# A change to a kernel

A Trainium2 kernel in raw Bass. Each change is traced through the code before it is run; then its result is given, and at the end why.

## The inputs

From the reference program:

~~~python
D_MODEL = 1024
BATCH = 1
SEQ = 1024
DEPTH = 1
CHUNK = 64
POOL_WINDOWS = (2, 4, 8, 16)
POOL_GROUP = 64
D_POOL = POOL_GROUP * len(POOL_WINDOWS)
N_HEADS = 8
HEAD_DIM = 64
D_ATTN = N_HEADS * HEAD_DIM
N_PREV_CHUNKS = 8
BAND = (N_PREV_CHUNKS + 1) * CHUNK
REL_CLIP = 128
N_REL = 2 * REL_CLIP + 1
D_CONV = 256
CONV_WIDTH = 31
D_FF = 4 * D_MODEL
N_BRANCH = 3
IN_SIZES = (D_POOL, D_ATTN, D_ATTN, D_ATTN, 2 * D_CONV, N_BRANCH * D_MODEL)
IN_SPLITS = tuple(int(v) for v in np.cumsum(IN_SIZES)[:-1])
D_IN = int(sum(IN_SIZES))
ALPHA = (2.0 * DEPTH) ** 0.25
BETA = (8.0 * DEPTH) ** -0.25
LN_EPS = 1e-5
NEG_INF = -1e30
kernel_name = "hybrid_chunk_causal_pool_attn_conv_block"
_drawn_inputs = setup_inputs
def setup_inputs(seed: int = 0) -> dict:
    key = jax.random.key(seed)
    ks = jax.random.split(key, 26)
    L, D = DEPTH, D_MODEL
    def nrm(k, shape, scale):
        return jax.random.normal(k, shape, jnp.float32) * scale
    return {
        'x': nrm(ks[0], (BATCH, SEQ, D), 1.0),
        'c': nrm(ks[1], (BATCH, D), 1.0),
        'w_ada': nrm(ks[2], (L, D, 6 * D), 0.5 * D ** -0.5),
        'b_ada': nrm(ks[3], (L, 6 * D), 0.02),
        'w_in': nrm(ks[4], (L, D, D_IN), D ** -0.5),
        'b_gate': nrm(ks[5], (L, N_BRANCH * D), 0.1),
        'w_pool': nrm(ks[6], (L, len(POOL_WINDOWS), POOL_GROUP, POOL_GROUP), POOL_GROUP ** -0.5),
        'pool_scale': 1.0 + nrm(ks[7], (L, D_POOL), 0.1),
        'rel_bias': nrm(ks[8], (L, N_HEADS, N_REL), 0.1),
        'conv_w': nrm(ks[9], (L, CONV_WIDTH, D_CONV), CONV_WIDTH ** -0.5),
        'conv_b': nrm(ks[10], (L, D_CONV), 0.02),
        'conv_ln_g': 1.0 + nrm(ks[11], (L, D_CONV), 0.05),
        'conv_ln_b': nrm(ks[12], (L, D_CONV), 0.02),
        'w_br_pool': nrm(ks[13], (L, D_POOL, D), BETA * D_POOL ** -0.5),
        'w_br_attn': nrm(ks[14], (L, D_ATTN, D), BETA * D_ATTN ** -0.5),
        'w_br_conv': nrm(ks[15], (L, D_CONV, D), BETA * D_CONV ** -0.5),
        'w_o': nrm(ks[16], (L, D, D), BETA * D ** -0.5),
        'ln_mix_g': 1.0 + nrm(ks[17], (L, D), 0.05),
        'ln_mix_b': nrm(ks[18], (L, D), 0.02),
        'w_ff1': nrm(ks[19], (L, D, D_FF), D ** -0.5),
        'b_ff1': nrm(ks[20], (L, D_FF), 0.02),
        'w_ff2': nrm(ks[21], (L, D_FF, D), BETA * D_FF ** -0.5),
        'b_ff2': nrm(ks[22], (L, D), 0.02),
        'ln_ff_g': 1.0 + nrm(ks[23], (L, D), 0.05),
        'ln_ff_b': nrm(ks[24], (L, D), 0.02),
    }
def setup_inputs(seed=0):
    import zlib
    import numpy as np
    out = dict(_drawn_inputs(seed))
    spreads = {}
    factors = {'b_ada': 3.627,
     'b_gate': 8.0,
     'pool_scale': 8.0,
     'rel_bias': 31.624,
     'conv_b': 8.0,
     'conv_ln_g': 34.385,
     'conv_ln_b': 64.0,
     'w_br_attn': 3.407,
     'ln_mix_b': 2.924,
     'b_ff1': 8.0,
     'b_ff2': 8.0,
     'ln_ff_b': 2.849}
    for name, (base, spread) in spreads.items():
        noise = np.random.default_rng([zlib.crc32(name.encode()), seed]).standard_normal(out[name].shape)
        drawn = base * np.exp(spread * noise) if base else spread * noise
        out[name] = __import__('jax').numpy.asarray(drawn.astype(out[name].dtype))
    for name, factor in factors.items():
        out[name] = (out[name] * factor).astype(out[name].dtype)
    return out
~~~

## The kernel

This version passes the check below. Parts that the changes do not touch are left out, as marked.

~~~python
import concourse.bass as bass
from concourse import mybir
from contextlib import ExitStack
SEQ = 1024
D = 1024
P = 128
KT = D // P
ST = SEQ // P
HALF = 512
D_POOL, D_ATTN, D_CONV = 256, 512, 256
CHUNK, N_PREV = 64, 8
HEADS, HEAD_DIM = 8, 64
PAIRS = HEADS // 2
# ... lines 14 to 28 left out
R_CONVB, R_CLNG, R_CLNB, R_PSC = 104, 106, 108, 110
ROWS_A, ROWS_C = 112, 2 * TAPS
N_P1 = 6
N_GATE0 = N_P1 + 3 * PAIRS
N_FF0 = N_GATE0 + 4 * KT
# ... lines 34 to 43 left out
STEPS = 2 * ST
PROJ = 3 * 2 * KT * 3
PER_STEP = PROJ // STEPS
EARLY = 2
N_SENT = ST - 2
# ... lines 49 to 55 stand in the diff
                w_ff1, b_ff1, w_ff2, b_ff2, ln_ff_g, ln_ff_b, out):
    f32, f32r = mybir.dt.float32, mybir.dt.float32r
    ALU, ACT = mybir.AluOpType, mybir.ActivationFunctionType
    KB = 1024
    base = (nc.sbuf_base + 63) // 64 * 64
    top = nc.sbuf_usable_end
    def at(name, shape, dt, offset):
        size = 4
        for n in shape[1:]:
            size *= n
        assert base + offset + size <= top, (name, base + offset + size - top)
        return nc.alloc_sbuf_tensor_at(name, shape, dt, offset=base + offset)
    act_hi = at("act_hi", [P, KT, SEQ], f32r, 0)
    act_lo = at("act_lo", [P, KT, SEQ], f32r, 32 * KB)
    mid = at("mid", [P, KT, SEQ], f32, 64 * KB)
# ... lines 71 to 73 left out
    X = 120 * KB
# ... lines 75 to 87 left out
    bias_rev = [at(f"bias_rev{i}", [P, BAND], f32, X + 64 * KB + 4 * BAND * i) for i in range(2)]
    probs = [at(f"probs{i}", [P, PADDED], f32, X + 68 * KB + 512 + 2560 * i) for i in range(2)]
    pt_hi = at("pt_hi", [P, BAND_BLOCKS, 2, P], f32r, X + 73 * KB + 512)
    pt_lo = at("pt_lo", [P, BAND_BLOCKS, 2, P], f32r, X + 78 * KB + 512)
    PAD = TAPS - 1
    h_pad = at("h_pad", [P, 2, PAD + SEQ], f32, X + 83 * KB + 512)
    ada_row = [h_pad[0:1, i // 2, PAD + i % 2 * HALF:PAD + (i % 2 + 1) * HALF] for i in range(4)]
    z_pool = mid[:, 0:2, :]
    w_pool_bd = at("w_pool_bd", [P, 2, P], f32, X + 92 * KB)
    sq = at("sq", [P, 2, SEQ], f32, X + 64 * KB)
    conv_sig = [at(f"conv_sig{i}", [P, SEQ], f32, X + (84 + 4 * i) * KB) for i in range(2)]
    conv_std = conv_sig[1]
    conv_sum = conv_sig[0]
    br_hi = at("br_hi", [P, KT, SEQ], f32r, X)
    br_lo = at("br_lo", [P, KT, SEQ], f32r, X + 32 * KB)
    gate_z = [at(f"gate_z{i}", [P, SEQ], f32, X + (92 + 4 * i) * KB) for i in range(2)]
    gate = [at(f"gate{i}", [P, SEQ], f32, X + (72 + 4 * i) * KB) for i in range(3)]
# ... lines 105 to 115 left out
    t1_raw, t4_raw, t3_raw, t2_raw = (at(n, [P, ST // 2, KT // 2, P], f32, X + (48 - 8 * i) * KB)
                                      for i, n in enumerate(("t1_raw", "t4_raw", "t3_raw", "t2_raw")))
# ... lines 118 to 125 left out
    p1_copy, u2, u3, u4 = (at(n, [P, HALF], f32, X + (48 + 2 * i) * KB)
                           for i, n in enumerate(("p1_copy", "u2", "u3", "u4")))
# ... lines 128 to 131 left out
    tw_rows = [at(f"tw_rows{i}", [P, 4, HALF], f32, offset) for i, offset in enumerate((X + 64 * KB, 88 * KB))]
# ... lines 133 to 143 left out
    q1, q2, q4 = (at(n, [P, 4, HALF], f32, X + (40 + 8 * i) * KB) for i, n in enumerate(("q1", "q2", "q4")))
# ... lines 145 to 154 left out
    cols = little("cols", [P, ROWS_A + ROWS_C])
# ... lines 156 to 189 left out
        pair, part = divmod(n - N_P1, 3)
# ... lines 191 to 193 left out
    with ExitStack() as ctx:
        ps = ctx.enter_context(nc.psum_tensor("ps", [P, 8, HALF], f32))
# ... lines 196 to 205 left out
        pool_w_in, rel_in, scratch_stored = sem("pool_w_in"), sem("rel_in"), sem("scratch_stored")
# ... lines 207 to 220 left out
        glu_sig_done, glu_done, zp_done, pooled_done = (
            sem("glu_sig_done"), sem("glu_done"), sem("zp_done"), sem("pooled_done"))
        h_done, half_hi, h_free = sem("h_done"), sem("half_hi"), [sem(f"h_free{i}") for i in range(2)]
        vt_done, vt_hi, vt_free = sem("vt_done"), sem("vt_hi"), sem("vt_free")
        scores_done, biased, exp_done, probs_done = (
            sem("scores_done"), sem("biased"), sem("exp_done"), sem("probs_done"))
        pt_done, pt_hi_done, pt_lo_done = sem("pt_done"), sem("pt_hi_done"), sem("pt_lo_done")
        pv_done, o_copied = sem("pv_done"), sem("o_copied")
        q_zeroed, conv_w_done, gate_in = sem("q_zeroed"), sem("conv_w_done"), sem("gate_in")
        means_summed = sem("means_summed")
        pm_done, pm_scaled, tap_done = sem("pm_done"), sem("pm_scaled"), sem("tap_done")
        csum_done, centred, squared, cvar_read = (
            sem("csum_done"), sem("centred"), sem("squared"), sem("cvar_read"))
# ... lines 234 to 237 left out
        g_done, sig_done, y_done, y_used, merged_step = (
            sem("g_done"), sem("sig_done"), sem("y_done"), sem("y_used"), sem("merged_step"))
# ... lines 240 to 329 left out
        def _(sp):
# ... lines 331 to 335 left out
            def load_ada(i):
                if 3 <= i < 7:
                    sp.wait_ge(reduced, ROW_ORDER.index(i - 3) + 1)
                elif i >= 7:
# ... lines 340 to 347 left out
            def load_x(tiles):
                for i in tiles:
                    sp.dma_start(mid[:, i, :], x_rows[i]).then_inc(x_in[i], 16)
            load_ada(0)
            load_x(range(2))
            for row, n, src in ((R_ADA, 48, b_ada), (R_GATE, 24, b_gate), (R_FF1, 32, b_ff1), (R_CONVB, 2, conv_b),
                                (R_CLNG, 2, conv_ln_g), (R_CLNB, 2, conv_ln_b), (R_PSC, 2, pool_scale)):
# ... lines 355 to 368 left out
            sp.dma_start(rel_dram, rel_ext[:, :]).then_inc(scratch_stored, 16)
# ... lines 370 to 372 left out
            def load_bias(pair):
                if pair >= 2:
                    sp.wait_ge(biased, STEPS * (pair - 1))
# ... lines 376 to 379 left out
            sp.wait_ge(scratch_stored, 16)
            load_bias(0)
            load_bias(1)
            load_block(9)
            for n in range(10, N_GATE0 + 3):
                if n == 12:
                    sp.wait_ge(gates_done, 4)
                    for i, t in enumerate((gate_mix, gate_ff)):
                        sp.dma_start(gate_dram[i:i + 1, :], t[0:1, :]).then_inc(scratch_stored, 16)
                if n == 14:
                    sp.wait_ge(consts_done, 6)
                    for g in range(4):
                        lo = 64 * (g % 2)
                        sp.dma_start(w_pool_bd[lo:lo + 64, g // 2, lo:lo + 64], w_pool[0, g]).then_inc(pool_w_in, 16)
                if n == N_P1 + 10:
                    load_bias(2)
                if n == N_GATE0 + 1:
# ... lines 397 to 401 left out
            sp.wait_ge(w_lo_done, N_GATE0 + 2)
            load_branches((N_GATE0 + 3) % 2, 0)
            with sp.Fori(2, KT) as j_next:
                j = j_next - 1
                first = [sp.snap(j * P + (C_GATE + b * D)) for b in range(3)]
                cut = [sp.snap(j * 4 + (N_GATE0 + b - 1)) for b in range(4)]
                for b in range(4):
# ... lines 409 to 411 left out
                    slot = (N_GATE0 + b) % 2
# ... lines 413 to 438 left out
            sp.wait_ge(scratch_stored, 48)
            for i, t in enumerate((gate_mix, gate_ff)):
# ... lines 441 to 444 left out
            for i in range(ST):
                sp.wait_ge(mg_lo_done, min(KT + i, 2 * LAST + 1))
                sp.dma_start(mid[:, i, :], x_rows[i]).then_inc(x_in[i], 16)
# ... lines 448 to 474 left out
            def spill(t):
                sp.wait_ge(res_done, t + 1)
                sp.dma_start(resid_rows[t], mid[:, t, :]).then_inc(spilled if t < ST - 1 else spilled_end, 16)
# ... lines 478 to 552 left out
        def _(pool):
# ... lines 554 to 564 left out
            for i, cs in enumerate((slice(BAND, PADDED), slice(0, PADDED - BAND))):
# ... lines 566 to 569 left out
            for g, window in enumerate((2, 4, 8, 16)):
# ... lines 571 to 578 left out
            def window_means(c, totals):
# ... lines 580 to 584 left out
                for rows, total in zip(halves, totals):
                    z = z_pool[rows, c, 0:16]
# ... lines 587 to 594 left out
            a, b = mid[:, 3, :], mid[:, 4, :]
            pool.wait_ge(zp_done, 1)
            z = z_pool[:, 0, :]
# ... lines 598 to 604 left out
            pool.wait_ge(pooled_done, 2)
            z = z_pool[:, 1, :]
            shifted_sum(a, z, 1)
            shifted_sum(b, a, 2)
            shifted_sum(a, b, 4)
            shifted_sum(b, a, 8, slice(64, P))
            window_means(1, (a, b))
            zero_q(1)
            pool.wait_ge(scratch_stored, 48)
            nc.gpsimd.memset(w_pool_bd[:, :, :], 0.0).then_inc(consts_done, 1)
            pool.wait_ge(consts_done, 6)
            pool.wait_ge(sig_done, EARLY)
            pool.wait_ge(conv_done, 2)
            pool.wait_ge(br_lo_done, KT)
            pool.wait_ge(y_done, 3)
            def load_rows(p):
                rows = w_ff2[0, 2 * p * P:2 * (p + 1) * P, :].rearrange("(i r) d -> r i d", r=P)
# ... lines 622 to 650 left out
            for t in range(ST + 1):
                if t < ST - 1:
                    pool.wait_ge(mix_scaled, t + 1)
                    nc.gpsimd.tensor_tensor(mid[:, t, :], mix_tmp[t % 2][:, :], ln_b[:, :], ALU.add).then_inc(x1_done, 1)
                    pool.wait_ge(x1_done, t + 1)
                if t >= 1:
                    pool.wait_ge(x1_scaled, t)
                    row = mid[:, t - 1, :]
                    nc.gpsimd.tensor_tensor(row, row, ff2_bias[:, :], ALU.add).then_inc(res_done, 1)
                    pool.wait_ge(res_done, t)
            for p in range(FF_PAIRS):
# ... lines 662 to 664 left out
                elif p == 1:
# ... lines 666 to 668 left out
                for i, (a, b, op) in enumerate(((a21, a22, ALU.add), (h_sum[0][:, :], a11, ALU.subtract),
# ... lines 670 to 681 left out
            for quad, t0, half in ((q1, 0, 0), (q2, 4, 0), (q4, 0, 1), (q4, 4, 1)):
                cs = slice(half * HALF, (half + 1) * HALF)
                if quad is q1:
                    pool.wait_ge(q1_saved, 4)
                else:
                    pool.wait_ge(quad_done, 4 if quad is q2 else 8)
# ... lines 688 to 698 left out
        early_per_step = EARLY * 48 // STEPS
        early_after = {24 * (r + 1) // early_per_step - 1: r for r in range(2 * EARLY)}
        LATE_CUTS = [(pair, r) for pair in range(1, PAIRS) for r in (1, 3, 5)] + [(PAIRS, 1)]
        def half_of(pair, i):
            if pair < PAIRS - 1 and i in half_after:
                return pair + 1, half_after[i]
            if pair == PAIRS - 1 and i in early_after:
                return PAIRS, early_after[i]
# ... lines 707 to 715 stand in the diff
                return nc.scalar.activation(out, in_, ACT.Copy, **kw)
            def cut_hi(n):
                act.wait_ge(w_arrived[n % 2], arrived(n))
                if n >= 2:
                    act.wait_ge(*block_used(n - 2))
                copy(w_hi[n % 2][:, :, :], w_raw[n % 2][:, :, :]).then_inc(w_hi_done, 1)
# ... lines 722 to 724 left out
            def norm(count, t, tile, src=mid):
                act.wait_ge(norm_ready, count + 1)
                nc.scalar.activation(tile, src[:, t, :], ACT.Identity, bias=neg_mean[:, t:t + 1],
                                     scale=rstd[:, t:t + 1]).then_inc(normed, 1)
            act.wait_ge(c_in, 16)
            nc.scalar.activation(c_sig[:, :], c_raw[:, :], ACT.Sigmoid).then_inc(head_sb_done, 1)
            def save_ada_row(i):
                act.wait_ge(head_ps_done, (1, 5, 4, 6)[i])
                copy(ada_row[i], ps[0:1, ADA_BANKS[i], :]).then_inc(head_sb_done, 1)
            for i in range(ST + 1):
                if i < ST:
                    take_root(i, i)
                if 1 <= i < ST:
                    norm(i - 1, i - 1, mid[:, i - 1, :])
                if i == 2:
                    save_ada_row(0)
                elif i == 4:
# ... lines 742 to 744 left out
            for k in range(KT):
# ... lines 746 to 753 left out
                nc.scalar.activation(u_tmp[k % 2][:, :], banks(2 * (k % 2)), ACT.Identity, bias=mod[:, k:k + 1],
                                     scale=mod[:, KT + k:KT + k + 1]).then_inc(u_tmp_done, 1)
            for n in range(N_P1):
# ... lines 757 to 764 left out
                if n >= 4:
                    copy(z_pool[:, n - 4, :], src).then_inc(zp_done, 1)
                cut_hi(n + 2)
            def take_half(pair, r):
                hz = 6 * pair + r
                part, half = divmod(r, 2)
                cs = slice(half * HALF, (half + 1) * HALF)
                src = ps[:, r % 2, :]
                act.wait_ge(h_done, hz + 1)
                if pair == PAIRS:
                    act.wait_ge(pm_scaled, 4)
                    copy(gate_z[part][:, cs], src).then_inc(h_free[r % 2], 1)
                elif part == 0:
                    if pair >= 2:
                        act.wait_ge(scores_done, STEPS * (pair - 1))
                    elif pair == 0:
                        act.wait_ge(partial_done, 10 - N_DIRECT)
                    else:
                        act.wait_ge(partial_done, 12 - N_DIRECT)
                    for h in range(2):
                        ins = copy(q_block(q_hi[pair % 2], h, half), head_rows(src, h), scale=HEAD_DIM ** -0.5)
                    ins.then_inc(half_hi, 1)
                elif part == 1:
                    if pair == 0:
                        act.wait_ge(partial_done, 11 - N_DIRECT)
                    copy(k_hi[pair % 2][:, cs], src).then_inc(half_hi, 1)
                else:
                    copy(mid[:, 5, cs], src).then_inc(h_free[r % 2], 1)
                if pair == PAIRS and r == 3:
                    act.wait_ge(w_arrived[1], arrived(N_GATE0 + 3))
                    act.wait_ge(*block_used(N_GATE0 + 1))
                    copy(w_hi[1][:, 0:6, :], w_raw[1][:, 0:6, :]).then_inc(w_hi_done, 1)
                elif r in (1, 3, 5):
                    cut_hi(N_P1 + 3 * pair + part + 2)
            def take_v(pair, half):
                act.wait_ge(vt_done, 2 * pair + half + 1)
# ... lines 801 to 803 left out
                else:
                    act.wait_ge(scratch_stored, 16)
                if pair >= 2:
                    act.wait_ge(pv_done, ST * (pair - 1))
                copy(v_hi[pair % 2][:, 4 * half:4 * half + 4, :], ps[:, 3, :].rearrange("p (t d) -> p t d", d=P))\
# ... lines 809 to 813 left out
            def cut_branch_hi(k):
                copy(br_hi[:, k, :], mid[:, k, :]).then_inc(br_hi_done, 1)
            N_STEPS = PAIRS * STEPS
            for a in range(N_STEPS + 2):
                pair, i = divmod(a, STEPS)
                if a < N_STEPS:
                    col, cs = a % (2 * STEPS), prob_cols(i)
                    act.wait_ge(biased, a + 1)
                    nc.scalar.activation(probs[a % 2][:, cs], probs[a % 2][:, cs], ACT.Exp,
                                         bias=neg_max[:, col:col + 1], scale=-1.0,
                                         accum_out=row_sum[:, col:col + 1]).then_inc(exp_done, 1)
                if a >= 3 and a % 2 == 1:
                    tile = (a - 3) // 2
                    act.wait_ge(pv_done, tile + 1)
                    if tile == ST:
                        act.wait_ge(pooled_done, 4)
                    ts = slice(tile % ST * P, (tile % ST + 1) * P)
                    for h in range(2):
                        rows = slice(h * HEAD_DIM, (h + 1) * HEAD_DIM)
                        o = ps[rows, 2, 0:2 * P].rearrange("p (c h q) -> p c h q", h=2, q=CHUNK)[:, :, h, :]
                        copy(mid[rows, 2 + tile // ST, ts].rearrange("p (c q) -> p c q", q=CHUNK), o)\
                            .then_inc(o_copied, 1)
                if 1 <= a <= N_STEPS:
                    b = a - 1
                    nb = blocks_of(b % STEPS // 2)
                    act.wait_ge(pt_done, b + 1)
                    if b >= 2:
                        act.wait_ge(pv_done, b // 2)
                    copy(pt_hi[:, BAND_BLOCKS - nb:, b % 2, :], banks(6)[:, 0:nb * P].rearrange("p (b q) -> p b q", q=P))\
                        .then_inc(pt_hi_done, 1)
# ... lines 844 to 856 stand in the diff
                nc.scalar.activation(gate[b][:, :], src, ACT.Sigmoid,
                                     bias=cols[:, bass.ds(j + (R_GATE + 8 * b), 1)]).then_inc(sig_done, 1)
            def cut_gate_hi(j, b):
# ... lines 860 to 874 stand in the diff
            nc.scalar.activation(conv_std[:, :], conv_std[:, :], ACT.Sqrt).then_inc(cstd_done, 1)
            for b in range(EARLY):
                gate_sigmoid(0, b, gate_z[b][:, :])
            act.wait_ge(y_done, 2)
            cut_gate_hi(0, 3)
            for t in range(2):
                act.wait_ge(cnormed, 2 if t == 1 else 1)
                nc.scalar.activation(conv_sig[t][:, :], mid[:, 6 + t, :], ACT.Sigmoid,
                                     bias=cols[:, R_CLNB + t:R_CLNB + t + 1],
                                     scale=cols[:, R_CLNG + t:R_CLNG + t + 1]).then_inc(conv_sig_done, 1)
            for t in range(2):
                act.wait_ge(conv_done, t + 1)
                cut_branch_hi(6 + t)
            act.wait_ge(g_done, 2)
# ... lines 889 to 891 left out
            act.wait_ge(g_done, 3)
# ... lines 893 to 895 left out
            act.wait_ge(g_done, 4)
# ... lines 897 to 901 left out
            def gate_half_step(j, b):
                act.wait_ge(g_done, j * 3 + (b + 1 - EARLY))
                if b == 0:
                    act.wait_ge(w_lo_done, j * 4 + (N_GATE0 + 2))
                gate_sigmoid(j, b, banks(2 * (b % 2)))
            def cut_hi_into(slot, count):
                act.wait_ge(w_arrived[slot], count)
                copy(w_hi[slot][:, :, :], w_raw[slot][:, :, :]).then_inc(w_hi_done, 1)
# ... lines 910 to 923 left out
            def cut_row_hi(k):
                act.wait_ge(row_in[k % 2], 16 * (k // 2 + 1))
                copy(br_hi[:, k, :], row_raw[k % 2][:, :]).then_inc(row_hi_done, 1)
            def cut_merged_hi(k, cs=slice(0, SEQ)):
                act.wait_ge(merged_step, 3 * (k + 1))
                copy(act_hi[:, k, cs], mid[:, k, cs]).then_inc(mg_hi_done, 1)
            act.wait_ge(y_done, 3 * KT)
            act.wait_ge(tw_summed, 6 * FF_PAIRS)
            copy(tmp[1][:, :], banks(2)).then_inc(y2_saved, 1)
# ... lines 933 to 946 left out
            act.wait_ge(g_done, 3 * KT - EARLY)
# ... lines 948 to 957 left out
            def scale_residual(q):
                copy(mid[:, q, :], mid[:, q, :], scale=ALPHA).then_inc(x1_scaled, 1)
# ... lines 960 to 971 left out
            for t in range(ST - 1):
                if t == 1:
                    act.wait_ge(row_in[0], 16 * (KT // 2 + 1))
                    act.wait_ge(row_lo_done, KT)
                    copy(plain_hi[:, :, :], plain_raw[:, :].rearrange("p (k n) -> p k n", n=P)).then_inc(w_hi_done, 1)
# ... lines 977 to 986 left out
            def cut_set_hi(p):
# ... lines 988 to 999 left out
                copy(set_hi[s][:, 2, :, :], raw_of(p)[:, KT // 2:, P:2 * P]).then_inc(set_hi_done, 1)
            def cut_sums_hi(p):
                act.wait_ge(s_added, 4 * (p - FIRST_PAIR + 1))
                copy(set_hi[p % 2][:, 3:7, :, :], sums_of(p)[:, :, :, :]).then_inc(set_hi_done, 1)
# ... lines 1004 to 1019 left out
            def finish_plain(n):
# ... lines 1021 to 1033 left out
                nc.scalar.activation(row, row, ACT.Square).then_inc(sq_done, 1)
            def cut_t_hi(i, out, raw):
                act.wait_ge(t_added, i)
                copy(out, raw).then_inc(t_hi_done, 1)
            def save_first(p):
# ... lines 1039 to 1043 left out
                copy(p1_copy[:, :], ps[:, prod_bank(p, 0), :]).then_inc(p1_saved, 1)
            def finish_h(p, i):
                row, n = h_buf[p % 2][:, i, :], 2 * p + i
                act.wait_ge(post_done, posts_before(p) + 6 + i)
                nc.scalar.activation(row, row, ACT.Relu,
                                     bias=cols[:, R_FF1 + n:R_FF1 + n + 1]).then_inc(relu_done, 1)
                act.wait_ge(relu_done, n + 1)
                nc.scalar.activation(row, row, ACT.Square).then_inc(sq_done, 1)
            def cut_k_hi(q):
# ... lines 1053 to 1058 left out
                copy(part_hi[s][:, :, :], k_raw[rs][:, :, :]).then_inc(k_hi_done, 1)
# ... lines 1060 to 1088 left out
            for q in range(RAWS, PRODUCTS * FF_PAIRS):
                cut_k_hi(q)
                if q == FF_PAIRS + AHEAD:
                    act.wait_ge(k_used, FF_PAIRS)
                    for t in range(4):
                        copy(q1[:, t, :], ps[:, quad_bank(0, t), :]).then_inc(q1_saved, 1)
# ... lines 1095 to 1103 left out
        def _(dve):
# ... lines 1105 to 1152 left out
            def gate_chunk(i):
                dve.wait_ge(reduced, i + 1)
                dve.wait_ge(ada_bias_in, 32)
                half = slice(i % 2 * HALF, i % 2 * HALF + HALF)
# ... lines 1157 to 1161 left out
            def mixer_columns(h):
# ... lines 1163 to 1168 left out
                scale = mod[:, KT + 4 * h:KT + 4 * h + 4]
                nc.vector.tensor_scalar_add(scale, scale, 1.0).then_inc(mod_done, 1)
            dve.wait_ge(head_ps_done, 3)
            nc.vector.tensor_copy(cols[:, 0:ROWS_A], ps[:, 4, 0:ROWS_A])
            nc.vector.tensor_copy(cols[:, ROWS_A:ROWS_A + ROWS_C], ps[:, 5, 0:ROWS_C]).then_inc(cols_done, 1)
# ... lines 1174 to 1189 left out
            def pool_means(c):
                dve.wait_ge(means_summed, 4 * c + 4)
                for half in range(2):
                    rows = slice(64 * half, 64 * half + 64)
                    z, total = z_pool[rows, c, 16:SEQ], mid[rows, 3 + half, 16:SEQ]
                    nc.vector.scalar_tensor_tensor(out=z, in0=total, scalar=inv_count[rows, c, 15:16], in1=z,
                                                   op0=ALU.mult, op1=ALU.subtract).then_inc(pooled_done, 1)
# ... lines 1197 to 1212 left out
            def take_half_lo(pair, r):
                part, half = divmod(r, 2)
                cs = slice(half * HALF, (half + 1) * HALF)
                src, s = ps[:, r % 2, :], pair % 2
                if part < 2 and pair < PAIRS:
# ... lines 1218 to 1226 left out
                    ins.then_inc(h_free[r % 2], 1)
            def take_v_lo(pair, half):
                dve.wait_ge(vt_hi, 2 * pair + half + 1)
                s, ts = pair % 2, slice(4 * half, 4 * half + 4)
                nc.vector.tensor_tensor(v_lo[s][:, ts, :], ps[:, 3, :].rearrange("p (t d) -> p t d", d=P),
                                        f(v_hi[s][:, ts, :]), ALU.subtract).then_inc(vt_free, 1)
# ... lines 1233 to 1244 left out
            for r in range(6):
# ... lines 1246 to 1259 left out
                elif r == 3:
                    conv_tap(1)
            tap = TAPS_AHEAD
            N_STEPS = PAIRS * STEPS
            for a in range(N_STEPS + 1):
                pair, i = divmod(a, STEPS)
                if a < N_STEPS:
                    col, cs = a % (2 * STEPS), prob_cols(i)
                    dve.wait_ge(scores_done, a + 1)
# ... lines 1269 to 1273 left out
                    nc.vector.tensor_tensor_reduce(out=like_scores(probs[a % 2][:, cs], i), in0=score_cols(i),
                                                   in1=like_scores(bias, i),
                                                   scale=-1.0, scalar=3e38, op0=ALU.add, op1=ALU.min,
                                                   accum_out=neg_max[:, col:col + 1]).then_inc(biased, 1)
                if a >= 1 and half_of(*divmod(a - 1, STEPS)):
                    take_half_lo(*half_of(*divmod(a - 1, STEPS)))
                if late_cut(a):
                    cut_lo_after(*half_of(*divmod(a - 1, STEPS)))
                else:
                    for n in range(2 if a == N_STEPS else 1):
                        conv_tap(tap)
                        tap += 1
                if a < N_STEPS:
# ... lines 1287 to 1290 left out
                if a >= 1:
                    b = a - 1
                    nb = blocks_of(b % STEPS // 2)
# ... lines 1294 to 1298 left out
                if a < N_STEPS and i < 2:
# ... lines 1300 to 1304 left out
            nc.vector.tensor_tensor(conv_sum[:, :], mid[:, 6, :], mid[:, 7, :], ALU.add).then_inc(tap_done, 1)
            def cut_branch_lo(k):
                dve.wait_ge(br_hi_done, k + 1)
                nc.vector.tensor_tensor(br_lo[:, k, :], mid[:, k, :], f(br_hi[:, k, :]), ALU.subtract)\
                    .then_inc(br_lo_done, 1)
            def cut_gate_lo(j, b):
                dve.wait_ge(w_hi_done, j * 4 + (N_GATE0 + b + 3))
                nc.vector.tensor_tensor(w_lo[b % 2][:, :, :], w_raw[b % 2][:, :, :], f(w_hi[b % 2][:, :, :]),
                                        ALU.subtract).then_inc(w_lo_done, 1)
            dve.wait_ge(w_hi_done, N_GATE0 + 4)
# ... lines 1315 to 1330 stand in the diff
            for k in range(3, 6):
                cut_branch_lo(k)
            def gate_product(j, y, bank=None):
                dve.wait_ge(y_done, j * 3 + (y + 1))
# ... lines 1335 to 1337 left out
                elif y == 1 and not (isinstance(j, int) and j == 0):
                    dve.wait_ge(merged_step, j * 3)
                dst = mid[:, bass.ds(j, 1), :].rearrange("p o s -> p (o s)") if y == 0 else tmp[0][:, :]
                nc.vector.tensor_tensor(dst, banks((4, 6, 2)[y] if bank is None else bank), gate[y][:, :], ALU.mult).then_inc(y_used, 1)
            def add_product(j, y, src=None):
                out_tile = mid[:, bass.ds(j, 1), :].rearrange("p o s -> p (o s)")
                dve.wait_ge(y_used, j * 3 + (y + 1))
                if y == 2 and src is not None:
                    dve.wait_ge(merged_step, j * 3 + 1)
                nc.vector.tensor_tensor(out_tile, out_tile, (tmp[0] if src is None else src)[:, :], ALU.add).then_inc(merged_step, y)
# ... lines 1348 to 1352 left out
            dve.wait_ge(csum_done, 2)
# ... lines 1354 to 1357 left out
            cut_gate_lo(0, 3)
            dve.wait_ge(centred, 2)
            dve.wait_ge(squared, 2)
            for t in range(2):
                acc = mid[:, 6 + t, :]
                nc.vector.tensor_tensor(acc, acc, conv_std[:, :], ALU.mult).then_inc(cnormed, 1)
            gate_product(0, 0, 6)
            for t in range(2):
                acc = mid[:, 6 + t, :]
                dve.wait_ge(conv_sig_done, t + 1)
                link(nc.vector.tensor_scalar(acc, acc, cols[:, R_CLNG + t:R_CLNG + t + 1],
                                             cols[:, R_CLNB + t:R_CLNB + t + 1], ALU.mult, ALU.add))
                nc.vector.tensor_tensor(acc, acc, conv_sig[t][:, :], ALU.mult).then_inc(conv_done, 1)
            for t in range(2):
                cut_branch_lo(6 + t)
            gate_product(0, 1, 4)
            cut_gate_lo(1, 0)
# ... lines 1375 to 1377 left out
            cut_gate_lo(1, 1)
            cut_gate_lo(1, 2)
            merge(1)
            cut_gate_lo(1, 3)
# ... lines 1382 to 1670 left out
        def _(pe):
# ... lines 1672 to 1680 left out
            def half_cols(h):
                return slice(h * HALF, (h + 1) * HALF)
# ... lines 1683 to 1739 left out
            for k in range(KT):
# ... lines 1741 to 1743 left out
                for h in range(2):
                    ins = product(ps[:, 4 + h, :], (w_part(0, k), act_part(k, half_cols(h))), k == 0, k == KT - 1)
# ... lines 1746 to 1748 left out
            for n in range(1, N_P1):
# ... lines 1750 to 1752 left out
                elif n == 4:
# ... lines 1754 to 1756 left out
                for h in range(2):
                    for k in range(KT):
                        ins = product(ps[:, 2 * (n % 2) + h, :], (w_part(n, k), act_part(k, half_cols(h))),
# ... lines 1760 to 1764 left out
            def project(pair, m):
                part, r = divmod(m, 48)
                half, kk = divmod(r, 24)
                k, term = divmod(kk, 3)
                n, hz = N_P1 + 3 * pair + part, 2 * part + half
# ... lines 1770 to 1773 left out
                (sh, sl), (mh, ml) = w_part(n, k), act_part(k, half_cols(half))
# ... lines 1775 to 1778 left out
            def wait_bank(pair, r):
                if pair == 0 and r < 2:
                    pe.wait_ge(zp_done, 1)
                else:
                    pe.wait_ge(h_free[r % 2], 3 * pair + r // 2)
            def transpose_v(pair, half):
                if half == 0:
                    for b in range(2):
# ... lines 1787 to 1794 stand in the diff
                    ts = slice((4 * half + t) * P, (4 * half + t + 1) * P)
                    ins = nc.tensor.transpose(ps[:, 3, t * P:(t + 1) * P], mid[:, 5, ts], ident[:, :])
                ins.then_inc(vt_done, 1)
            def scores(a):
                pair, i = divmod(a, STEPS)
                s, width = pair % 2, width_of(i)
                if i == 0:
                    if pair < 2:
                        pe.wait_ge(q_zeroed, 4 * (pair + 1))
                    for b in range(2):
                        pe.wait_ge(h_free[b], 3 * pair + 2)
# ... lines 1806 to 1808 left out
                else:
                    pe.wait_ge(biased, a)
# ... lines 1811 to 1818 left out
                ins.then_inc(scores_done, 1)
            def transpose_probs(a):
# ... lines 1821 to 1825 left out
                nb = blocks_of(a % STEPS // 2)
# ... lines 1827 to 1830 left out
            def weigh(tile):
                pair, t = divmod(tile, ST)
# ... lines 1833 to 1835 left out
                if t == 0:
                    pe.wait_ge(vt_free, 2 * pair + 2)
                if tile >= 1:
                    pe.wait_ge(o_copied, 2 * tile)
# ... lines 1840 to 1845 left out
                                  b == 0, b == nb - 1)
                ins.then_inc(pv_done, 1)
            for m in range(PROJ):
                project(0, m)
# ... lines 1850 to 1864 stand in the diff
                return ins
            def gate_half(b, h, ks=range(KT)):
                for k in ks:
                    ins = product(ps[:, 2 * (b % 2) + h, :], (w_part(b, k), act_part(k, half_cols(h))),
                                  k == 0, k == KT - 1)
                return ins
            def between(a, part):
                pair, i = divmod(a, STEPS)
                per = PER_STEP if pair < PAIRS - 1 else early_per_step
                if pair < PAIRS:
                    for m in range(per * i + part * (per // 2), per * i + (per if part else per // 2)):
                        project(pair + 1, m)
            for a in range(N_STEPS + 2):
                pair, i = divmod(a, STEPS)
                if a < N_STEPS:
# ... lines 1880 to 1883 left out
                if a == N_STEPS:
                    pe.wait_ge(h_free[0], 3 * PAIRS + EARLY)
                    pe.wait_ge(w_lo_done, N_GATE0 + 3)
                    gate_half(2, 0, range(3))
                if 1 <= a <= N_STEPS:
# ... lines 1889 to 1904 stand in the diff
                    cs = half_cols(h)
                    for k in range(k0, k1):
                        ins = product(ps[:, bank + h, :], (part(k), (br_hi[:, k, cs], br_lo[:, k, cs])),
                                      k == k0, k == k1 - 1)
                ins.then_inc(y_done, 1)
            def branches(j):
                pe.wait_ge(w_lo_done, j * 4 + (N_GATE0 + 4))
                for y, bank in enumerate((4, 6, 2)):
# ... lines 1913 to 1918 stand in the diff
            branch(0, lambda k: w_part(3, k), 6)
# ... lines 1920 to 1928 stand in the diff
            gate_half(0, 1).then_inc(g_done, 1)
            pe.wait_ge(w_lo_done, N_GATE0 + 6)
            pe.wait_ge(cvar_read, 1)
            gate_half(1, 0)
            gate_half(1, 1).then_inc(g_done, 1)
# ... lines 1934 to 1937 left out
            pe.wait_ge(w_lo_done, N_GATE0 + 7)
            pe.wait_ge(sig_done, 4)
            gate_half(2, 0)
            gate_half(2, 1).then_inc(g_done, 1)
            pe.wait_ge(y_used, 3)
            branches(1)
            with pe.Fori(2, LAST) as j:
                for b in range(3):
                    pe.wait_ge(w_lo_done, j * 4 + (N_GATE0 + b + 1))
                    if b == 2:
                        pe.wait_ge(sig_done, j * 3 + 1)
                    gate_half(b, 0)
                    gate_half(b, 1).then_inc(g_done, 1)
                branches(j)
            pe.wait_ge(w_lo_done, N_LAST + 1)
            for y, (k0, k1, bank) in enumerate(((0, 2, 4), (2, 6, 6), (6, 8, 2))):
                pe.wait_ge(y_used, 3 * (LAST - 1) + y + 1)
                for h in range(2):
                    cs = half_cols(h)
                    for k in range(k0, k1):
                        ins = product(ps[:, bank + h, :], (w_part(0, k), (br_hi[:, k, cs], br_lo[:, k, cs])),
                                      k == k0, k == k1 - 1)
                ins.then_inc(y_done, 1)
            for b in range(3):
# ... lines 1962 to 1964 left out
                elif b == 2:
                    pe.wait_ge(sig_done, 3 * LAST + 1)
                for h in range(2):
                    for k in range(KT):
                        ins = product(ps[:, 2 * (b % 2) + h, :], (w_part(b + 1, k), act_part(k, half_cols(h))),
# ... lines 1970 to 1972 left out
                ins.then_inc(g_done, 1)
# ... lines 1974 to 2116 left out
~~~

## The check

Each version is built for the chip and then run in the instruction-level simulator with its race detector on. The run must end, and the outputs must be finite and agree with the reference within bounds. A version can fail by a data race, a semaphore race, a deadlock, NaN or inf, wrong values, a read of memory that it has not written, or a refusal by the build. The simulator fills memory that was never written with NaN and refuses most reads of bytes that still belong to an earlier tile. The race detector takes semaphore waits and drains, with what follows from them, as order. Queue order serves between TensorE's matmuls and transposes, except in the row-tile case below; on another engine it does not order a compute instruction's write after an earlier compute instruction's read, whatever the distance. It also counts as data races, when nothing orders them, two engines on one PSUM bank and 32-partition quadrant, reads included; two matmuls from different row tiles of one tiling mode into one bank and quadrant; and two Pool instructions in which different Q7 cores both read or both write the same 16 partitions, the cores being counted from each operand's start partition. A wait on an engine's compute instruction covers its earlier compute instructions. Most reads of SBUF or PSUM bytes last written under another tensor's name are refused, padding included.

## Change 1, to the kernel above

~~~diff
--- before.py
+++ after.py
@@ -49,7 +49,7 @@
 N_DIRECT = 3
 ROW_ORDER = (0, 2, 1, 3)
 ADA_BANKS = (0, 2, 1, 6)
-MIX_STEP = 24
+MIX_BANKS = (3, 4, 5, 1)
 TAPS_AHEAD = 2
 def trunk_layer(nc, x, c, w_ada, b_ada, w_in, b_gate, w_pool, pool_scale, rel_bias, conv_w, conv_b,
                 conv_ln_g, conv_ln_b, w_br_pool, w_br_attn, w_br_conv, w_o, ln_mix_g, ln_mix_b,
@@ -707,9 +707,6 @@
             return None
         def late_cut(a):
             return a >= 1 and a - 1 < PAIRS * STEPS and half_of(*divmod(a - 1, STEPS)) in LATE_CUTS
-        def pool_mix_unit(a):
-            u = (a - MIX_STEP) // 2
-            return u if a >= MIX_STEP and a % 2 == 0 and u < 4 else None
         @block.scalar
         def _(act):
             def copy(out, in_, **kw):
@@ -844,13 +841,14 @@
                 if a < N_STEPS and i < 2:
                     take_v(pair, i)
                 if a == N_STEPS:
+                    for u in range(4):
+                        t, half = divmod(u, 2)
+                        act.wait_ge(pm_done, u + 1)
+                        copy(mid[:, t, half * HALF:(half + 1) * HALF], ps[:, MIX_BANKS[u], :],
+                             scale=cols[:, R_PSC + t:R_PSC + t + 1]).then_inc(pm_scaled, 1)
+                    act.wait_ge(pm_scaled, 4)
                     cut_branch_hi(0)
                     cut_branch_hi(1)
-                if pool_mix_unit(a) is not None:
-                    t, half = divmod(pool_mix_unit(a), 2)
-                    act.wait_ge(pm_done, 2 * t + half + 1)
-                    copy(mid[:, t, half * HALF:(half + 1) * HALF], ps[:, 3, :],
-                         scale=cols[:, R_PSC + t:R_PSC + t + 1]).then_inc(pm_scaled, 1)
                 if half_of(pair, i):
                     take_half(*half_of(pair, i))
             def gate_sigmoid(j, b, src):
@@ -860,15 +858,16 @@
                 act.wait_ge(w_arrived[b % 2], gate_arrived(j, b + 2) if b < 2 else gate_arrived(j + 1, b - 2))
                 copy(w_hi[b % 2][:, :, :], w_raw[b % 2][:, :, :]).then_inc(w_hi_done, 1)
             act.wait_ge(o_copied, N_STEPS)
-            for k in range(2, 6):
+            cut_branch_hi(2)
+            for t in range(2):
+                act.wait_ge(centred, t + 1)
+                nc.scalar.activation(sq[:, t, :], mid[:, 6 + t, :], ACT.Square).then_inc(squared, 1)
+            for k in range(3, 6):
                 cut_branch_hi(k)
             act.wait_ge(g_done, 1)
             cut_gate_hi(0, 2)
             act.wait_ge(tap_done, 2 * TAPS)
             gate_sigmoid(0, 2, banks(0))
-            for t in range(2):
-                act.wait_ge(centred, t + 1)
-                nc.scalar.activation(sq[:, t, :], mid[:, 6 + t, :], ACT.Square).then_inc(squared, 1)
             act.wait_ge(br_lo_done, 3)
             copy(conv_w_hi[:, :, :], w_raw[1][:, 6:8, :]).then_inc(conv_w_done, 1)
             act.wait_ge(cvar_read, 1)
@@ -1315,16 +1314,16 @@
             nc.vector.tensor_tensor(w_lo[1][:, 0:6, :], w_raw[1][:, 0:6, :], f(w_hi[1][:, 0:6, :]), ALU.subtract)\
                 .then_inc(w_lo_done, 1)
             cut_branch_lo(0)
-            cut_branch_lo(1)
-            cut_gate_lo(0, 2)
             dve.wait_ge(csum_done, 1)
             for t in range(2):
                 acc = mid[:, 6 + t, :]
                 nc.vector.scalar_tensor_tensor(out=acc, in0=banks(4), scalar=-1.0 / D_CONV, in1=acc,
                                                op0=ALU.mult, op1=ALU.add).then_inc(centred, 1)
+            cut_branch_lo(1)
             cut_branch_lo(2)
             dve.wait_ge(squared, 2)
             nc.vector.tensor_tensor(sq[:, 0, :], sq[:, 0, :], sq[:, 1, :], ALU.add).then_inc(squared, 1)
+            cut_gate_lo(0, 2)
             dve.wait_ge(conv_w_done, 1)
             nc.vector.tensor_tensor(conv_w_lo[:, :, :], w_raw[1][:, 6:8, :], f(conv_w_hi[:, :, :]), ALU.subtract)\
                 .then_inc(conv_w_done, 1)
@@ -1787,8 +1786,6 @@
                         pe.wait_ge(h_free[b], 3 * pair + 3)
                     if pair == 0:
                         pe.wait_ge(zp_done, 2)
-                    elif pair * STEPS > MIX_STEP:
-                        pe.wait_ge(pm_scaled, 4)
                 if 2 * pair + half > 0:
                     pe.wait_ge(vt_free, 2 * pair + half)
                 for t in range(4):
@@ -1850,15 +1847,15 @@
                 if m in (23, 71, 119):
                     reduce_chunk(9 + m // 48)
             N_STEPS = PAIRS * STEPS
-            def mix_pool(u):
-                if u == 0:
-                    pe.wait_ge(vt_free, 2 * (MIX_STEP // STEPS + 1))
-                    pe.wait_ge(pooled_done, 4)
-                    pe.wait_ge(pool_w_in, 64)
-                else:
-                    pe.wait_ge(pm_scaled, u)
-                nc.tensor.matmul(ps[:, 3, :], w_pool_bd[:, u // 2, :], z_pool[:, u // 2, half_cols(u % 2)],
-                                 start=True, stop=True).then_inc(pm_done, 1)
+            def mix_pool():
+                pe.wait_ge(pooled_done, 4)
+                pe.wait_ge(pool_w_in, 64)
+                pe.wait_ge(vt_free, 2 * PAIRS)
+                pe.wait_ge(biased, N_STEPS)
+                pe.wait_ge(h_free[1], 3 * PAIRS + EARLY)
+                for u, bank in enumerate(MIX_BANKS):
+                    nc.tensor.matmul(ps[:, bank, :], w_pool_bd[:, u // 2, :], z_pool[:, u // 2, half_cols(u % 2)],
+                                     start=True, stop=True).then_inc(pm_done, 1)
             def conv_sums(bank, src):
                 for h in range(2):
                     ins = nc.tensor.matmul(ps[:, bank + h, :], ones_row[:, :], src[:, half_cols(h)], start=True, stop=True)
@@ -1889,16 +1886,14 @@
                     transpose_probs(a - 1)
                 if a < N_STEPS and i < 2:
                     transpose_v(pair, i)
-                if pool_mix_unit(a) is not None:
-                    mix_pool(pool_mix_unit(a))
                 between(a, 1)
                 if a == N_STEPS:
+                    mix_pool()
                     gate_half(2, 0, range(3, KT))
-            pe.wait_ge(h_free[1], 3 * PAIRS + EARLY)
-            gate_half(2, 1).then_inc(g_done, 1)
-            pe.wait_ge(biased, N_STEPS)
+            pe.wait_ge(pm_scaled, 4)
             pe.wait_ge(tap_done, 2 * TAPS + 1)
             conv_sums(4, conv_sum).then_inc(csum_done, 1)
+            gate_half(2, 1).then_inc(g_done, 1)
             def branch(y, part, bank):
                 k0, k1 = ((0, 2), (2, 6), (6, 8))[y]
                 for h in range(2):
@@ -1913,6 +1908,9 @@
                     if y == 2:
                         pe.wait_ge(sig_done, j * 3 + 2)
                     branch(y, lambda k: w_part(3, k), bank)
+            pe.wait_ge(squared, 3)
+            pe.wait_ge(o_copied, N_STEPS)
+            conv_sums(2, sq[:, 0, :]).then_inc(csum_done, 1)
             pe.wait_ge(w_lo_done, N_GATE0 + 4)
             pe.wait_ge(br_lo_done, 2)
             pe.wait_ge(pt_lo_done, N_STEPS)
@@ -1920,9 +1918,6 @@
             pe.wait_ge(w_lo_done, N_GATE0 + 5)
             pe.wait_ge(sig_done, 1)
             gate_half(0, 0)
-            pe.wait_ge(squared, 3)
-            pe.wait_ge(o_copied, N_STEPS)
-            conv_sums(2, sq[:, 0, :]).then_inc(csum_done, 1)
             pe.wait_ge(br_lo_done, 6)
             pe.wait_ge(centred, 2)
             branch(1, lambda k: w_part(3, k), 4)
~~~

### Trace

1. The diff, hunk by hunk.
- Constants: `MIX_STEP = 24` goes; `MIX_BANKS = (3, 4, 5, 1)` comes.
- `pool_mix_unit` is removed.
- ACT main loop: the per-step pool-mix copy (PSUM bank 3 to `mid` tiles 0 and 1, `pm_scaled`) at a = 24, 26, 28, 30 goes. Four copies from banks 3, 4, 5, 1 come at `a == N_STEPS`, then a wait on `pm_scaled` 4.
- ACT tail: the two squares into `sq` move between `cut_branch_hi(2)` and `cut_branch_hi(3)`.
- DVE tail: `cut_branch_lo(1)` moves behind the centring, and `cut_gate_lo(0, 2)` behind the `sq` sum.
- PE `transpose_v`: an `elif` wait on `pm_scaled` 4 goes.
- PE `mix_pool`: four matmuls in a row, with waits on `pooled_done`, `pool_w_in`, `vt_free`, `biased` and `h_free[1]`.
- PE loop: the mix call moves to `a == N_STEPS`; `conv_sums(4, ...)` now precedes `gate_half(2, 1)`.
- PE tail: `conv_sums(2, ...)` moves ahead of `branch(0, ...)`.

2. Constants by hand. `ST` is 8, so `STEPS` is 16; `PAIRS` is 4, so `N_STEPS` is 64. The old mix steps 24 to 30 lie in pair 1. The new mix is at a = 64, after all four pairs.

3. Operands of the new mix. Each matmul takes 128 x 128 by 128 x 512 fp32 and fills one 2 KiB bank; ACT reads PSUM and writes SBUF with a `[P, 1]` scale from `cols`. These are the forms the removed lines had, with the bank index alone changed. They are legal on the Trainium skill's PSUM page: one output per bank, and ACT may read PSUM.

4. Banks of the new mix. Is bank 3 free? It held the V transposes; `pe.wait_ge(vt_free, 2 * PAIRS)` asks for 8, the last DVE half of pair 3, which itself follows ACT's `vt_hi`. Banks 4 and 5: `biased` at 64 covers DVE's read of the last scores, if scores lie there (the lines giving `score_cols` are left out). Bank 1 holds the odd projection halves; `h_free[1]` at 3*4 + 2 = 14 covers its last taker. The waits close the banks.

5. That last wait deserves a second look: who raises `h_free[1]` to 14? Pairs 0 to 3 give three each, 12 in all. The last two come from `take_half(PAIRS, r)` with r = 1 and 3: `copy(gate_z[part][:, cs], src).then_inc(h_free[r % 2], 1)`. These run on ACT.

6. When does ACT run `take_half(PAIRS, r)`? `early_per_step = EARLY * 48 // STEPS` is 96 // 16 = 6. `early_after` is {24*(r+1)//6 - 1: r}, that is {3: 0, 7: 1, 11: 2, 15: 3}. `half_of(3, i)` returns (4, 0) at i = 3, (4, 1) at i = 7, (4, 2) at 11 and (4, 3) at 15. So ACT meets them at a = 51, 55, 59 and 63, by `if half_of(pair, i): take_half(*half_of(pair, i))` at the end of each iteration. All four stand before a = 64 in ACT's stream.

7. What does `take_half` wait for there? The branch is `if pair == PAIRS: act.wait_ge(pm_scaled, 4)` and then the copy to `gate_z`. No hunk touches it. Is `pm_scaled` 4 by a = 51? Before the change ACT raised it at a = 24, 26, 28, 30, so it stood at 4 long before.

8. After the change, the printed increments of `pm_scaled` are those in the loop `for u in range(4)` under `if a == N_STEPS`, on the same ACT queue. The left-out lines could hold another, but the old protocol counted exactly one per mix unit: `pe.wait_ge(pm_scaled, u)` before unit u reused bank 3. An extra increment ahead of the last mix unit's copy would have broken that count. So `pm_scaled` is likely 0 when ACT reaches a = 51.

9. Follow it. ACT at a = 51, i = 3, passes `h_done` 25, then sits at `pm_scaled >= 4`. The increments lie 13 iterations later in its own stream. The Trainium skill's PSUM page states that ScalarE's queue is strict FIFO, so no later copy can pass the wait. Could another engine release it? PE's mix only raises `pm_done`, and PE would itself need `exp_done`-dependent work and `h_free[1]` at 14, both of which need ACT. ACT waits on itself.

10. Why the wait stands there: `w_pool_bd` lies at X + 92 KB, and `gate_z[0]` at X + 92 KB too. The copy to `gate_z[0]` would overwrite the pool weights before the mix at a = 64 reads them. The wait is thus a real order, and the move of the mix puts it after its own consumer. PE's wait in `mix_pool` on `h_free[1]` 14 closes the same circle from the other side.

11. The remaining places, briefly. `conv_sums(2, ...)` writes banks 2 and 3: `o_copied` 64 frees bank 2, and `pm_scaled` 4, awaited before `conv_sums(4, ...)`, frees bank 3. The chain of squares runs `csum_done` 1 on PE, `centred` on DVE, squares on ACT, sum on DVE (`squared` 3), `conv_sums(2)`: ACT needs only `cut_branch_hi(2)` before it and DVE only `br_hi_done` 3, so it has no cycle of its own. `cut_gate_lo(0, 2)` later on DVE waits for `cut_gate_hi(0, 2)`, which needs `g_done` 1; PE issues that before it waits for `squared` 3, so this too can proceed.

12. `sq` spans X + 64 KB to X + 72 KB and overlaps `bias_rev` and `probs[0]`. ACT squares only after `centred`, which follows `csum_done`; PE raises that after its last transposes, and DVE centres after its last bias. Ordered.

13. Weighing. Steps 6 to 10 give a self-wait on ACT at a = 51 that holds on every schedule and comes before any of the moved tail code runs. With ACT stopped, `exp_done` stays short, PE and DVE stall behind it, and no output is stored. The forecast is a hang in pair 3.

Verdict before the run: it deadlocks (chance of passing: 2 in 100).

### Result

The version deadlocked.

~~~text
DeadlockException: Deadlock detected!
simulate(): machine quiescent with 11 timeline(s) still parked — deadlock:
  Core 0: ACT waits for an instruction of its own.
  The program has branches, so an instruction said to be still to come may never run.
  Core 0: ACT is stuck at I-2270 (Activation, kernel.py:713): pm_scaled (Sem177) is 0 and must be >= 4. ACT I-2368 (Activation, kernel.py:713) would add 1, but comes 61 instructions after this wait, on the same engine; 3 more instructions would add to it.
  Core 0: DVE is stuck at I-4379 (Reciprocal, kernel.py:1287): exp_done (Sem165) is 52 and must be >= 53. ACT I-2272 (Activation, kernel.py:819) would add 1, but comes 1 instruction after I-2270, where ACT is stuck; 11 more instructions would add to it.
  Core 0: PE is stuck at I-8067 (EventSemaphore, just before kernel.py:1673): pt_lo_done (Sem169) is 51 and must be >= 52. DVE I-4383 (TensorTensor, kernel.py:1294) would add 1, but comes 2 instructions after I-4379, where DVE is stuck; 12 more instructions would add to it.
  Core 0: PL is stuck at I-1095 (EventSemaphore, just before kernel.py:623): sig_done (Sem191) is 0 and must be >= 2. ACT I-2394 (Activation, kerne
~~~

## Trying a fix

Steps 6 to 10 found it: ACT's I-2270 needs `pm_scaled` 4, while I-2368 comes 61 instructions later. `gate_z[0]` covers `w_pool_bd`, so the wait must stay. The four-bank mix must precede a = 51; a = 50 follows the last V transposes and needs no new memory.

~~~diff
--- before.py
+++ after.py
@@ -51,4 +51,5 @@
 ADA_BANKS = (0, 2, 1, 6)
 MIX_BANKS = (3, 4, 5, 1)
+MIX_STEP = (PAIRS - 1) * STEPS + 2
 TAPS_AHEAD = 2
 def trunk_layer(nc, x, c, w_ada, b_ada, w_in, b_gate, w_pool, pool_scale, rel_bias, conv_w, conv_b,
@@ -841,5 +842,5 @@
                 if a < N_STEPS and i < 2:
                     take_v(pair, i)
-                if a == N_STEPS:
+                if a == MIX_STEP:
                     for u in range(4):
                         t, half = divmod(u, 2)
@@ -847,4 +848,5 @@
                         copy(mid[:, t, half * HALF:(half + 1) * HALF], ps[:, MIX_BANKS[u], :],
                              scale=cols[:, R_PSC + t:R_PSC + t + 1]).then_inc(pm_scaled, 1)
+                if a == N_STEPS:
                     act.wait_ge(pm_scaled, 4)
                     cut_branch_hi(0)
@@ -1852,9 +1854,10 @@
                 pe.wait_ge(pool_w_in, 64)
                 pe.wait_ge(vt_free, 2 * PAIRS)
-                pe.wait_ge(biased, N_STEPS)
-                pe.wait_ge(h_free[1], 3 * PAIRS + EARLY)
+                pe.wait_ge(biased, MIX_STEP + 1)
+                pe.wait_ge(h_free[1], 3 * PAIRS)
                 for u, bank in enumerate(MIX_BANKS):
                     nc.tensor.matmul(ps[:, bank, :], w_pool_bd[:, u // 2, :], z_pool[:, u // 2, half_cols(u % 2)],
                                      start=True, stop=True).then_inc(pm_done, 1)
+                pe.wait_ge(pm_scaled, 4)
             def conv_sums(bank, src):
                 for h in range(2):
@@ -1887,11 +1890,13 @@
                 if a < N_STEPS and i < 2:
                     transpose_v(pair, i)
+                if a == MIX_STEP:
+                    mix_pool()
                 between(a, 1)
                 if a == N_STEPS:
-                    mix_pool()
                     gate_half(2, 0, range(3, KT))
-            pe.wait_ge(pm_scaled, 4)
+            pe.wait_ge(biased, N_STEPS)
             pe.wait_ge(tap_done, 2 * TAPS + 1)
             conv_sums(4, conv_sum).then_inc(csum_done, 1)
+            pe.wait_ge(h_free[1], 3 * PAIRS + EARLY)
             gate_half(2, 1).then_inc(g_done, 1)
             def branch(y, part, bank):
~~~

At a = 50 `vt_free` 8, `biased` 51 and `h_free[1]` 12 free the four banks; PE's wait for `pm_scaled` 4 holds later scores and projections off them. ACT copies before its wait at a = 51. The tail regains `biased` 64 and `h_free[1]` 14. The risks are a PE and ACT circle at a = 50 through left-out lines, and a fault in the moved convolution tail that the deadlock hid. Chance of passing: 83 in 100.

The patched version passed the check.

The run confirms the cause and the patch, but on no chip, and proves no hunk alone. It cures the fault and keeps the four-bank run and the reordered tail, but gives up the mix's place at a = 64; PE now waits at a = 50 for ACT's copies. "the wait must stay" is too strict: what must stay is that the `gate_z[0]` copy follows the mix's matmuls, and once ACT's copies stand ahead of it, their wait on `pm_done` 4 gives that order too (not run without the other wait). "must precede a = 51" is too strict as well: ACT's copies need only precede `take_half` in that iteration. Both needs hold only while the weights keep their address. The wait on `h_free[1]` 12 repeats one in `transpose_v`.

## Why change 1 failed

In-order issue on ACT decides the case; the message shows it, and the Trainium skill's PSUM page states strict FIFO for that queue. Before the change the copies ran at a = 24 to 30, ahead of the wait in `take_half`. Dropping that wait from the changed kernel, and nothing else, would have let `gate_z[0]` overwrite the weights (not run). A chip would hang too.

The trace in hindsight. The forecast was right. Steps 6 to 9 decided it. Step 8's doubt about an unseen increment is settled: the message gives `pm_scaled` as 0, names one increment, later on ACT, and counts three more, which fits the four copies of the printed loop. In step 10, "puts it after its own consumer" holds if "it" is the mix and the consumer is the wait on `pm_scaled`; the `gate_z` copy itself reads `ps[:, r % 2, :]` and takes nothing from the mix. Step 12 lists "`bias_rev` and `probs[0]`" under `sq`; `probs[1]` starts at X + 71 KB, so `sq`, ending at X + 72 KB, overlaps it too. Step 4, and the try's claim that `biased` 51 frees banks 4 and 5, rest partly on the left-out lines of `score_cols`. The patched version keeps the moved tail, and its run found no second fault there.

To carry over. When a change moves the instructions that raise a semaphore later in a queue, list every remaining wait on that semaphore, and check by loop index that none which needs their counts now stands before them, on the same engine or on another engine that they wait for; then ask which shared bytes such a wait protected.
